# A change to a kernel

A Trainium2 kernel in raw Bass. Each change is traced through the code before it is run; then its result is given, and at the end why.

## The inputs

From the reference program:

~~~python
D_MODEL = 1024
BATCH = 1
SEQ = 256
DEPTH = 2
GRID_W = 64
CTX_LEN = 256
EPS = 1e-6
N_BRANCH = 4
BRANCH_W = 512
POOL_GROUPS = 4
POOL_GC = BRANCH_W // POOL_GROUPS
POOL_WINDOWS = (2, 4, 8, 16)
DIFF_HEADS = 4
DIFF_DH = 64
DIFF_DV = BRANCH_W // DIFF_HEADS
DIFF_QBLOCK = 128
ROPE_BASE = 10000.0
SGU_GROUPS = 4
SGU_GC = BRANCH_W // SGU_GROUPS
SGU_CHUNK = 128
NA_HEADS = 8
NA_DH = BRANCH_W // NA_HEADS
NA_WIN_R = 8
NA_WIN_C = 16
N_EXPERTS = 16
EC_CAPACITY = 2
D_EXPERT = 1024
COL_SIZES = (
    DIFF_HEADS * 2 * DIFF_DH,
    BRANCH_W,
    BRANCH_W,
    BRANCH_W,
    DIFF_HEADS * 2 * DIFF_DH,
    BRANCH_W,
    BRANCH_W,
    BRANCH_W,
    BRANCH_W,
    N_BRANCH * D_MODEL,
)
KV_COLS = sum(COL_SIZES[:4])
IN_COLS = sum(COL_SIZES)
kernel_name = "hybrid_gated_branch_dit_block"
_drawn_inputs = setup_inputs
def setup_inputs(seed: int = 0) -> dict:
    key = jax.random.key(seed)
    ks = jax.random.split(key, 24)
    nrm = lambda k, shape, s: jax.random.normal(k, shape, jnp.float32) * s
    D, L, E, F = D_MODEL, DEPTH, N_EXPERTS, D_EXPERT
    return {
        'x': nrm(ks[0], (BATCH, SEQ, D), 1.0),
        'c': nrm(ks[1], (BATCH, D), 1.0),
        'ctx': nrm(ks[2], (BATCH, CTX_LEN, D), 1.0),
        'c_ctx': nrm(ks[3], (D,), 1.0),
        'w_mod': nrm(ks[4], (L, D, 6 * D), 0.5 * D ** -0.5),
        'b_mod': nrm(ks[5], (L, 6 * D), 0.02),
        'norm1_g': 1.0 + nrm(ks[6], (L, D), 0.02),
        'norm2_g': 1.0 + nrm(ks[7], (L, D), 0.02),
        'w_in': nrm(ks[8], (L, D, IN_COLS), D ** -0.5),
        'pool_w': nrm(ks[9], (L, POOL_GROUPS, POOL_GC, POOL_GC), POOL_GC ** -0.5),
        'pool_scale': 1.0 + nrm(ks[10], (L, BRANCH_W), 0.1),
        'diff_lambda': nrm(ks[11], (L, 4, DIFF_DH), 0.1),
        'diff_subln_g': 1.0 + nrm(ks[12], (L, DIFF_DV), 0.02),
        'sgu_norm_g': 1.0 + nrm(ks[13], (L, BRANCH_W), 0.02),
        'sgu_w': nrm(ks[14], (L, SGU_GROUPS, SGU_CHUNK, SGU_CHUNK), SGU_CHUNK ** -0.5),
        'sgu_b': 1.0 + nrm(ks[15], (L, SGU_GROUPS, SGU_CHUNK), 0.1),
        'na_rpb': nrm(ks[16], (L, NA_HEADS, 2 * NA_WIN_R - 1, 2 * NA_WIN_C - 1), 0.1),
        'w_br': nrm(ks[17], (L, N_BRANCH, BRANCH_W, D), BRANCH_W ** -0.5),
        'w_out': nrm(ks[18], (L, D, D), D ** -0.5),
        'router_w': nrm(ks[19], (L, D, E), D ** -0.5),
        'moe_w1': nrm(ks[20], (L, E, D, F), D ** -0.5),
        'moe_w3': nrm(ks[21], (L, E, D, F), D ** -0.5),
        'moe_w2': nrm(ks[22], (L, E, F, D), F ** -0.5),
        'final_g': 1.0 + nrm(ks[23], (D,), 0.02),
    }
def setup_inputs(seed=0):
    import zlib
    import numpy as np
    out = dict(_drawn_inputs(seed))
    spreads = {}
    factors = {'norm1_g': 5.33,
     'norm2_g': 5.848,
     'diff_lambda': 3.451,
     'diff_subln_g': 8.0,
     'sgu_norm_g': 8.0,
     'sgu_b': 3.22,
     'na_rpb': 8.0,
     'final_g': 2.908}
    for name, (base, spread) in spreads.items():
        noise = np.random.default_rng([zlib.crc32(name.encode()), seed]).standard_normal(out[name].shape)
        drawn = base * np.exp(spread * noise) if base else spread * noise
        out[name] = __import__('jax').numpy.asarray(drawn.astype(out[name].dtype))
    for name, factor in factors.items():
        out[name] = (out[name] * factor).astype(out[name].dtype)
    return out
~~~

## The kernel

This version passes the check below. Parts that the changes do not touch are left out, as marked.

~~~python
import math
from contextlib import ExitStack
import numpy as np
import concourse.bass as bass
from concourse import mybir
D = 1024
T = 256
L = 2
GRID_W = 64
NBR = 4
E = 16
CAP = 2 * T // E
# ... lines 13 to 16 left out
KD = D // 128
MQ = 256
PQ = D // MQ
NEG = -1.0e30
NSLOT = 6
# ... lines 22 to 25 left out
PIECES = 4
GROUPS = [("su", "f", 3584), ("sv", "t", 4096), ("pz", "f", 3072), ("dk", "f", 0), ("dv", "t", 512),
          ("nk", "f", 1024), ("nv", "t", 1536), ("dq", "f", 2048), ("nq", "f", 2560)]
# ... lines 29 to 34 stand in the diff
MERGE_ORDER = (0, 2, 1, 3)
KV_CHUNKS = 4 * (1 + max(i for i, g in enumerate(GROUPS) if g[0] in KV))
C_ID, C_SELC = 0, 128
# ... lines 38 to 41 left out
C_IOTA, C_MASK = 1032, 1064
C_CNT = 1128
C_ALL = C_CNT + 4 * 16
# ... lines 45 to 48 left out
S_ALL = S_B + 4 * KD * L
def shape_constants():
# ... lines 51 to 65 left out
    col = 63 - p % 64
# ... lines 67 to 80 left out
        self.sem, self.per_layer = sem, per_layer
    def at(self, layer, count):
        return self.sem, sum(self.per_layer[:layer]) + count
# ... lines 84 to 92 left out
def w_units(l):
    units, later, nw, na, nt = [], [], 0, 0, 0
    for i, (name, kind, col) in enumerate(GROUPS):
        wide = name in KV or streams(l) == 2
        tiles = 4 if wide else 2
# ... lines 98 to 104 stand in the diff
                units.append(dict(kind="part", name=name, ch=ch, q=q, banks=[(nw + m) % 4 for m in range(tiles)]))
                if ch == 3:
                    for m in range(tiles):
# ... lines 108 to 124 left out
    return u["kind"] == "w" or (u["kind"] == "part" and u["ch"] < 3) or (u["kind"] == "tile" and u["last"])
# ... lines 126 to 130 left out
def tr_units(l):
    blocks = attention_blocks(l)
    nb = len(blocks)
    units = []
# ... lines 135 to 178 left out
    half, slots = NBR * KD // 2, attention_slots(l)
# ... lines 180 to 188 left out
    n, k, order = len(u["att"]), len(events), []
# ... lines 190 to 195 left out
def build(nc, A, out):
# ... lines 197 to 202 left out
    with ctx:
        def sb(name, shape, dt=f32, where=ctx):
            return where.enter_context(nc.sbuf_tensor(name, shape, dt))
        def signal(name, *per_layer):
            return Signal(ctx.enter_context(nc.semaphore(name)), list(per_layer))
        def counter(name):
            return ctx.enter_context(nc.semaphore(name))
        ring_par = sb("ring_par", [128, 8192])
        ring = ring_par[:, 0:NSLOT * 1024].rearrange("p (a b) -> p a b", a=NSLOT)
# ... lines 212 to 221 left out
        cst = sb("cst", [128, C_ALL])
        stay = sb("stay", [128, S_ALL])
        bm = sb("bm", [128, 2, MQ])
        small = sb("small", [128, 256])
        cond = sb("cond", [128, KD, 32])
        ones_of = sb("ones_of", [128, 2, 32])
        modp = sb("modp", [128, 2, MQ])
        modA = sb("modA", [128, 2, 2, KD])
        modB = sb("modB", [128, 2, 2, KD])
# ... lines 231 to 241 left out
            wr = sb("wr", [128, 2, 2, 1024], f32r, mixers)
            hTr = sb("hTr", [128, 2, KD, 2 * T], f32r, mixers)
# ... lines 244 to 246 left out
        PS = ctx.enter_context(nc.psum_tensor("PS", [128, 8, 512], f32))
# ... lines 248 to 315 left out
        half = small[:, 12:16]
# ... lines 317 to 327 left out
        at = work[:, 4:6, :]
# ... lines 329 to 331 left out
        NT = [2 * streams(l) for l in range(L)]
        norms = [(0, 0, 2), (0, 1, streams(0)), (1, 0, 2), (1, 1, streams(1)), (2, 0, 1)]
        loaded = [counter(f"slot_loaded{i}") for i in range(NSLOT)]
# ... lines 335 to 340 left out
        consts_loaded = counter("consts_loaded")
        x_loaded = counter("x_loaded")
        par_loaded = [counter(f"par_loaded{l}") for l in range(L)]
        bias_loaded = counter("bias_loaded")
# ... lines 345 to 350 stand in the diff
        MODS = [SUMMED[l] + len(late_mod(l)) for l in range(L)]
        MS = [MOD0 + MODS[0], MODS[1]]
        BY_Q, BY_N = [list(v) for v in zip(*[chunk_plan(l) for l in range(L)])]
        PLAN_Q, PLAN_N = [list(v) for v in zip(*[sum_plan(l) for l in range(L)])]
        mod_step = signal("mod_step", KD * (MOD0 + 1), KD)
        mod_taken = signal("mod_taken", *[KD * n for n in SUMMED])
        mod_total = signal("mod_total", *SUMMED)
        def first_summed(l):
            return MOD0 if l == 0 else 0
# ... lines 360 to 367 stand in the diff
        gate_store = nc.dram_tensor("gate_store", (L, 2, 2, PQ, MQ), f32).ap()
        gate_stored = signal("gate_stored", *[16 * 2 * streams(l) for l in range(L)])
# ... lines 370 to 384 left out
        tmp_act = signal("tmp_act", 4, 4)
        tmp_dve = signal("tmp_dve", 4, 4)
        h_hi = signal("h_hi", 8, 8)
        h_lo = signal("h_lo", 8, 8)
        w_hi = signal("w_hi", NC_ALL, NC_ALL)
        w_lo = signal("w_lo", NC_ALL, NC_ALL)
        chunk_sum = signal("chunk_sum", NC_ALL - 2, NC_ALL - 2)
        rw_scaled = signal("rw_scaled", 1, 1)
        WU = [w_units(l) for l in range(L)]
# ... lines 394 to 422 left out
        NM = NBR * KD
# ... lines 424 to 509 left out
        items, item_at = [], {}
        def item(kind, l, idx, release):
            item_at[kind, l, idx] = (len(items) % NSLOT, len(items) // NSLOT)
            items.append((kind, l, idx, release))
# ... lines 514 to 518 left out
            return (wbr_early if n < HALF else wbr_late)[:, n % 2, :, :]
        def mod_item(l, n, k):
            item("mod", l, KD * n + k, mod_step.at(l, step_of(l, n, k)))
# ... lines 522 to 533 stand in the diff
                item("chunk", l, NW + u["n"] + 2, w_lo.at(l, NW + u["n"] + 3))
                for n in branch_items(u["n"]):
                    item("br", l, n, projs.at(l, n + 1) if n < SPLIT else wbr_lo.at(l, n - SPLIT + 1))
# ... lines 537 to 542 left out
        def mod_of(l, n):
            if l == 0:
                if n < MOD0:
                    return 0, 1 - n
                n -= MOD0
# ... lines 548 to 559 stand in the diff
            return 5 if n == MS[l] - 1 else 7
        def logits_bank(l):
            return 2 if NT[l] == 4 else 4
# ... lines 563 to 579 left out
        def _(sync):
            w_mod_v = A["w_mod"].rearrange("l (k p) n -> l p k n", p=128)
# ... lines 582 to 584 left out
            def load_items(lo, hi):
                for n in range(lo, hi):
                    kind, l, idx, _ = items[n]
# ... lines 588 to 594 stand in the diff
                        src = A["w_br"][l, idx]
                        dst = dst[:, 0:512]
                    elif idx < NW + NM:
                        src = A["w_in"][l, idx]
                    else:
                        src = w_out_v[l, idx - NW - NM]
                    sync.dma_start(dst, src).then_inc(loaded[n % NSLOT], 16)
# ... lines 602 to 605 left out
            def load_late(l):
                sync.wait_ge(*projs.at(l, NM))
                ml, part = mod_of(l, MS[l] - 1)
                for k in range(NSLOT, KD):
                    sync.dma_start(late_w[:, k - NSLOT, :],
                                   w_mod_v[ml, :, k, part * D:(part + 1) * D]).then_inc(late_loaded[k - NSLOT], 16)
            def store_gates(l, n):
                ml, part = mod_of(l, n)
                sync.wait_ge(*mod_part.at(l, n + 1))
                for s in range(streams(ml)):
                    sync.dma_start(gate_store[ml, part // 3, s, :, :], modp[s::32, n % 2, :]).then_inc(gate_stored.sem, 16)
            def spread_gates(l, n):
                ml, part = mod_of(l, n)
                NS = streams(ml)
                sync.wait_ge(*gate_stored.at(l, 16 * NS * (1 + part // 3)))
# ... lines 621 to 631 left out
            for n, (kind, l, idx, _) in enumerate(items):
                if kind == "chunk" and idx == NW + 3:
                    gates_out[n] = (l, first_summed(l) + summed_mods(l).index((l, 2)))
                if kind == "chunk" and idx == NW + HALF + 7:
                    gates_back[n] = (l, first_summed(l) + summed_mods(l).index((l, 2)))
            sync.dma_start(stay[:, :], A["stay"]).then_inc(consts_loaded, 16)
# ... lines 638 to 644 stand in the diff
            sync.dma_start(bm[:, :, :], A["gate_bias"][0]).then_inc(gate_bias_loaded[0], 16)
            for l in range(L):
                end = max(n for n, it in enumerate(items) if it[1] == l) + 1
# ... lines 648 to 652 left out
                def load_slot(i, n, first, pieces=1, c=0):
                    _, s, turn = e_place(l, n, first)
                    width = 4 * D // pieces
                    cols_ = slice(c * width, (c + 1) * width)
                    if c:
                        sync.dma_start(espace[s][:, cols_], rows_of(i, n)[:, cols_]).then_inc(e_loaded[s], 16)
# ... lines 659 to 667 left out
                def load_extra(n, pieces=1, c=0):
                    e = n - ESLOT
                    width = 4 * D // pieces
                    cols_ = slice(c * width, (c + 1) * width)
# ... lines 672 to 679 left out
                def load_last():
                    for g0 in range(0, G, 2):
                        for hh in range(2):
                            for g in (g0, g0 + 1):
                                n = 5 * G + g
                                _, s, turn = e_place(l, n, False)
# ... lines 686 to 733 left out
        def _(pe):
            def mm(o, a, b, first, last):
                return nc.tensor.matmul(o, a, b, start=first, stop=last)
            def take(key):
                slot, use = item_at[key]
                pe.wait_ge(loaded[slot], 16 * (use + 1))
                return ring[:, slot, :]
            def three(o, wh, wl, ah, al, first, last, weights_move):
                if weights_move:
                    mm(o, ah, wh, first, False)
                    mm(o, ah, wl, False, False)
                    return mm(o, al, wh, False, last)
                mm(o, wh, ah, first, False)
                mm(o, wh, al, False, False)
                return mm(o, wl, ah, False, last)
            def mod_post(l, n):
                part = mod_of(l, n)[1]
                if part % 3 == 2:
                    return
                pe.wait_ge(*mod_part.at(l, n + 1))
                col = 256 + 32 * (part // 3) + 16 * (part % 3)
                turned = PS[:, 7, col:col + 16].rearrange("p (j c s) -> p c j s", j=PQ, c=2)
# ... lines 756 to 764 stand in the diff
                    w = take(("mod", l, KD * n + k))
                else:
                    pe.wait_ge(late_loaded[k - NSLOT], 16 * (l + 1))
                    w = late_w[:, k - NSLOT, :]
                if k == 0 and n:
                    pe.wait_ge(*mod_part.at(l, n))
                mod_products(l, n, cond[:, k, :], w, k == 0, k == KD - 1).then_inc(mod_step.sem, 1)
            def mod_products(l, n, stationary, w, first, last):
                o = PS[:, mod_bank(l, n), 0:MQ]
                by_fours = w.rearrange("q (a p b c) -> q a b p c", a=2, b=2, c=2)
                for j in range(PQ):
                    if mod_of(l, n)[1] in (3, 4):
                        dst = o[32 * j:32 * j + 32, :].rearrange("q (p c) -> q p c", c=2)
                        src = by_fours[:, j // 2, j % 2, :, :]
                    else:
                        dst, src = o[32 * j:32 * j + 32, :], w[:, j * MQ:(j + 1) * MQ]
                    i = nc.tensor.matmul(dst, stationary, src, start=first, stop=last,
                                         tile_position=(0, 32 * j), skip_group_check=True)
# ... lines 783 to 792 left out
            def mod_work(l, plan, u):
                sums, turns, _ = plan[l]
# ... lines 795 to 798 left out
            def transposes(l, banks):
                for s, kp in banks:
                    pe.wait_ge(*xn_ready.at(2 * l, 1 + max(tile_order(2 * l).index(2 * s + j) for j in range(2))))
                    for kk in range(2):
                        for j in range(2):
                            k = 2 * kp + kk
                            i = nc.tensor.transpose(PS[:, 4 * s + kp, kk * T + j * 128:kk * T + (j + 1) * 128],
                                                    xn[:, at_tile(2 * s + j), k * 128:(k + 1) * 128], ident)
                    i.then_inc(xt_ready.sem, 1)
            pe.wait_ge(consts_loaded, 32)
            pe.wait_ge(cond_ready, 2)
            pe.wait_ge(half_ready, 4)
# ... lines 811 to 855 stand in the diff
                        continue
                    if l and u["kind"] == "part" and u["q"] == 6:
                        transposes(l, tr_banks(l)[4:])
                    if u["kind"] in ("w", "part"):
                        mod_work(l, PLAN_Q, u["q"])
                    if u["kind"] == "part":
                        q = u["q"]
                        pe.wait_ge(*w_lo.at(l, q + 1))
                        for m, bank in enumerate(u["banks"]):
# ... lines 865 to 871 left out
                            if m == len(u["banks"]) - 1:
                                i.then_inc(chunk_sum.sem, 1)
                            elif u["ch"] == 3:
                                i.then_inc(tile_sum.sem, 1)
                        continue
# ... lines 877 to 886 stand in the diff
                            if q == 0 and k % 2 == 0:
                                pe.wait_ge(*h_lo.at(l, k // 2 + 1))
                            if l and q == 12 and k == 0:
                                pe.wait_ge(*h_lo.at(l, 8))
# ... lines 891 to 893 left out
                        i.then_inc(chunk_sum.sem, 1)
# ... lines 895 to 920 left out
                def score(b):
                    kind, s, qt, h = blocks[b]
                    q, k = (region["dq"], region["dk"]) if kind == "diff" else (region["nq"], region["nk"])
                    k0, nk = (0, 2 * T) if s == 0 else (T, T)
# ... lines 925 to 1115 left out
                W = G * CAP
# ... lines 1117 to 1220 left out
                if l == 0:
                    when(combT_ready, 1, 1, NP[l] - 1)
                    for j in range(2):
                        for h in range(2):
                            when(y_ready, 2, h + 1, NP[l] - 1)
                            for st in range(2):
                                rows = slice(st * W, (st + 1) * W)
# ... lines 1228 to 1233 left out
        @block.scalar
        def _(act):
            act.wait_ge(consts_loaded, 32)
# ... lines 1237 to 1244 stand in the diff
                if j >= 2:
                    act.wait_ge(*chunk_sum.at(l, j - 1))
                nc.scalar.activation(wr[:, j % 2, 0, :], ring[:, slot, :], ACT.Copy).then_inc(w_hi.sem, 1)
# ... lines 1248 to 1261 left out
            def part_high(l, t):
                    if t % 2:
                        act.wait_ge(*tmp_dve.at(l, t // 2 + 1))
                    else:
                        act.wait_ge(*tmp_act.at(l, t // 2 + 1))
                    s, kp, _ = mod_pairs(l)[t]
                    nc.scalar.activation(stream_of(l, 0, slice(2 * kp, 2 * kp + 2), s),
                                         htmp[:, t % 4, :].rearrange("p (k t) -> p k t", k=2), ACT.Copy)\
                        .then_inc(h_hi.sem, 1)
            def part_modulated(l, t):
                    s, kp, turned = mod_pairs(l)[t]
                    act.wait_ge(*xt_ready.at(l, turned + 1))
                    if t >= 4:
                        act.wait_ge(*h_lo.at(l, t - 3))
                    for kk in range(2):
                        k = 2 * kp + kk
                        ins = nc.scalar.activation(htmp[:, t % 4, kk * T:(kk + 1) * T],
                                                   PS[:, 4 * s + kp, kk * T:(kk + 1) * T],
                                                   ACT.Identity, bias=modB[:, 0, s, k:k + 1],
# ... lines 1281 to 1296 stand in the diff
                elif q in (6, 8):
                    part_modulated(l, q - 2)
                elif q in (7, 9):
                    part_high(l, q - 3)
                    part_high(l, q - 2)
            act.wait_ge(x_loaded, 32)
            for l in range(L):
# ... lines 1304 to 1310 stand in the diff
                act.wait_ge(*lam_prod.at(l, 1))
                nc.scalar.activation(lam[:, 2:4], lam[:, 0:2], ACT.Exp).then_inc(lam_exp.sem, 1)
                units, counts = WU[l]
                n_aux = 0
                for u in units:
# ... lines 1316 to 1322 left out
                    bank = PS[:, u["bank"], :]
# ... lines 1324 to 1329 left out
                    if u["kind"] == "tile":
                        act.wait_ge(*(chunk_sum.at(l, u["q"] + 1) if u["last"] else tile_sum.at(l, u["sums"])))
# ... lines 1332 to 1347 left out
                def attention(i_):
                    for u in tr:
                        if u["slot"] == i_ and u["kind"] == "o":
                            _, s, qt, _ = blocks[4 * u["g"]]
# ... lines 1352 to 1512 left out
        def _(pool):
            steps = [0]
            def step(ins):
                steps[0] += 1
                ins.then_inc(pool_step, 1)
                pool.wait_ge(pool_step, steps[0])
# ... lines 1519 to 1523 left out
            def roots(nn, *which):
                for s in which:
                    pool.wait_ge(*mean_done.at(nn, s + 1))
                    c = norm_pair(nn, s)
                    pool.tensor_tensor(rstd[:, c], ms[:, c], half[:, 0:2], ALU.pow).then_inc(rstd_done.sem, 1)
            def norm_roots(nn, n_streams):
                for s in range(n_streams):
                    pool.wait_ge(*sq_done.at(nn, 2 * s + 2))
                    c = norm_pair(nn, s)
                    inverse_root(ss[:, c], ms[:, c], rstd[:, c], 2, 1.0 / D, rstd_done.sem)
            pool.memset(cond[:, :, :], 0.0).then_inc(cond_ready, 1)
            pool.memset(half, -0.5).then_inc(half_ready, 1)
# ... lines 1536 to 1540 left out
            for l in range(L):
                NS = streams(l)
                tok = NS * T
                if l:
                    pool.wait_ge(extra_used, sum(EXTRA[:l]))
                    pool.dma_start(par[:, :], A["par"][l]).then_inc(par_loaded[l], 16)
                    if late_mod(l - 1):
                        pool.wait_ge(*mod_part.at(l - 1, MS[l - 1]))
# ... lines 1549 to 1564 stand in the diff
                inverse_root(vmv[:, 0:2 * NS, 1], vms, vrstd, 2 * NS, 1.0, v_rstd.sem)
                n = last_of(WU[l][0], "pz", "w")
                pool.wait_ge(*w_act.at(l, n["act"]))
# ... lines 1568 to 1595 left out
                for h in range(8):
                    th = tb[:, 6 * h:6 * h + 6, :]
                    ins = pool.tensor_tensor(th, th, cst[:, C_MASK:C_MASK + GRID_W].unsqueeze(1).broadcast_to([128, 6, GRID_W]),
                                             ALU.add)
                ins.then_inc(bias_masked.sem, 1)
                for g in range(NG[l] // 2):
                    pool.wait_ge(*o_mean.at(l, g + 1))
                    pool.tensor_tensor(orstd, oms, half, ALU.pow).then_inc(o_rstd.sem, 1)
                for c in POOL_ADDS[l]:
# ... lines 1605 to 1607 left out
                    pool.tensor_tensor(xs_, xs_, mix_tmp(c), ALU.add).then_inc(mix_x_pool.sem, 1)
                norm_roots(2 * l + 1, NS)
            for m in range(2):
                pool.wait_ge(*mean_done.at(4, m + 1))
                pool.tensor_tensor(rstd[:, m:m + 1], ms[:, m:m + 1], half[:, 0:1], ALU.pow).then_inc(rstd_done.sem, 1)
        @block.vector
        def _(dve):
            steps = [0]
            def step(ins):
                steps[0] += 1
# ... lines 1618 to 1624 stand in the diff
                nc.vector.tensor_tensor(wr[:, j % 2, 1, :], ring[:, slot, :], wr[:, j % 2, 0, :].bitcast(f32),
                                        ALU.subtract).then_inc(w_lo.sem, 1)
            def accumulate(l, a, k):
                key = ("mod", l, KD * (first_summed(l) + a) + k)
                slot, use = item_at[key]
                dve.wait_ge(loaded[slot], 16 * (use + 1))
# ... lines 1631 to 1644 left out
            def mod_work(l, plan, u):
                sums, _, cols = plan[l]
                if u in sums:
# ... lines 1648 to 1654 stand in the diff
                    dve.wait_ge(*mod_total.at(l, n - first_summed(l) + 1))
                else:
                    dve.wait_ge(*mod_step.at(l, step_of(l, n, KD - 1)))
                if l == 0 and n == MS[l] - 2:
                    dve.wait_ge(*gate_stored.at(l, 16 * NGS[l]))
                if part % 3 < 2:
                    nc.vector.tensor_copy(modp[:, n % 2, :], PS[:, mod_bank(l, n), 0:MQ]).then_inc(mod_part.sem, 1)
                    return
                dve.wait_ge(gate_bias_loaded[l], 16)
                nc.vector.tensor_tensor(modp[:, n % 2, :], PS[:, mod_bank(l, n), 0:MQ], bm[:, part // 3, :], ALU.add)\
                    .then_inc(mod_part.sem, 1)
# ... lines 1666 to 1688 stand in the diff
                nc.vector.tensor_scalar(ms[:, c], ss[:, c], 1.0 / D, EPS, ALU.mult, ALU.add).then_inc(mean_done.sem, 1)
            def normalise(nn, s, which=(0, 1)):
                dve.wait_ge(*rstd_done.at(nn, s + 1))
# ... lines 1692 to 1695 left out
            def part_low(l, t):
                    s, kp, _ = mod_pairs(l)[t]
                    dve.wait_ge(*h_hi.at(l, t + 1))
                    nc.vector.tensor_tensor(stream_of(l, 1, slice(2 * kp, 2 * kp + 2), s),
                                            htmp[:, t % 4, :].rearrange("p (k t) -> p k t", k=2),
                                            stream_of(l, 0, slice(2 * kp, 2 * kp + 2), s).bitcast(f32),
                                            ALU.subtract).then_inc(h_lo.sem, 1)
            def part_modulated(l, t):
                    s, kp, turned = mod_pairs(l)[t]
                    dve.wait_ge(*xt_ready.at(l, turned + 1))
                    if t >= 4:
                        dve.wait_ge(*h_lo.at(l, t - 3))
                    for kk in range(2):
                        k = 2 * kp + kk
                        ins = nc.vector.tensor_scalar(htmp[:, t % 4, kk * T:(kk + 1) * T],
                                                      PS[:, 4 * s + kp, kk * T:(kk + 1) * T],
                                                      modA[:, 0, s, k:k + 1], modB[:, 0, s, k:k + 1],
                                                      ALU.mult, ALU.add)
# ... lines 1714 to 1728 stand in the diff
                        part_low(l, t - 2)
                    part_low(l, t - 1)
                part_low(l, upto - 1)
            def add_last(l, places):
                for s, j, h in places:
                    dve.wait_ge(*comb_sum.at(l, 2 * NT[l] * (NP[l] - 1) + 4 * j + 2 * h + s + 1))
                    xs_ = x[:, 2 * s + j, h * 512:(h + 1) * 512]
                    nc.vector.tensor_tensor(xs_, xs_, PS[:, last_bank(j, h, s), :], ALU.add).then_inc(comb_x.sem, 1)
# ... lines 1737 to 1747 left out
            dve.wait_ge(cond_ready, 2)
            dve.wait_ge(x_loaded, 32)
            mean_square(0, 0)
# ... lines 1751 to 1762 stand in the diff
                lam_init = 0.8 - 0.6 * math.exp(-0.3 * l)
                if l:
                    add_last(l - 1, ((0, 0, 0), (0, 0, 1), (0, 1, 0), (0, 1, 1), (1, 0, 0), (1, 0, 1)))
                    mean_square(2 * l, 0)
                    add_last(l - 1, ((1, 1, 0),))
                    normalise(2 * l, 0)
# ... lines 1769 to 1776 stand in the diff
                lt = modp[:, 0, 0:128].rearrange("p (a c) -> p a c", a=2)
                step(nc.vector.tensor_tensor(lt, lp[:, :, 0, :], lp[:, :, 1, :], ALU.mult))
# ... lines 1779 to 1785 left out
                units, counts = WU[l]
                n_aux = 0
                sv_last = last_of(units, "sv", "tile")
                for u in units:
# ... lines 1790 to 1797 left out
                    if u.get("by") == "dve":
                        bank = PS[:, u["bank"], :]
                        if u["kind"] == "rope":
                            dve.wait_ge(*aux_sum.at(l, n_aux))
                            two = region[u["name"]][:, 2 * u["pair"]:2 * u["pair"] + 2, 0:T]
                            turned = work[:, 4, :].rearrange("p (a b) -> p a b", a=2)
# ... lines 1804 to 1821 left out
                            if u["kind"] == "tile":
# ... lines 1823 to 2026 left out
                RE = NS * E
# ... lines 2028 to 2142 left out
    rows = w.reshape(L, KD, 128, -1).transpose(0, 2, 1, 3)
    blocks = np.empty((L, NW + NBR * KD, 128, KD * 128), np.float32)
    for q in range(NW):
        _, form, c = GROUPS[q // 4]
        ch = q % 4
# ... lines 2148 to 2157 left out
    rows = w.reshape(L, NBR, 4, 128, KD, 128)[:, list(MERGE_ORDER)]
# ... lines 2159 to 2169 left out
    wide = lambda v: np.broadcast_to(v.reshape(1, -1), (128, v.size))
    par = np.zeros((L, 128, P_ALL), np.float32)
    stay = np.zeros((128, S_ALL), np.float32)
# ... lines 2173 to 2183 left out
        for n, part in enumerate((0, 1, 3, 4)):
# ... lines 2185 to 2188 left out
    for n, part in enumerate((2, 5)):
# ... lines 2190 to 2195 left out
    d.update(w_in=input_blocks(a["w_in"]), w_br=branch_blocks(a["w_br"]), na_rpb=position_bias(a["na_rpb"]))
    d.update(par=par, stay=stay, cst=shape_constants(), gate_bias=gate_bias, final_g=np.ascontiguousarray(wide(a["final_g"])))
# ... lines 2198 to 2209 left out
~~~

## The check

Each version is built for the chip and then run in the instruction-level simulator with its race detector on. The run must end, and the outputs must be finite and agree with the reference within bounds. A version can fail by a data race, a semaphore race, a deadlock, NaN or inf, wrong values, a read of memory that it has not written, or a refusal by the build. The simulator fills memory that was never written with NaN and refuses most reads of bytes that still belong to an earlier tile.

## Change 1, to the kernel above

~~~diff
--- before.py
+++ after.py
@@ -29,6 +29,7 @@
 KV = ("dk", "dv", "nk", "nv")
 GATE_COL = 4608
 AUX = ("rope", "f", "pool")
+OPEN, OPEN_BANKS = 4, (0, 4, 1, 5)
 POOL_AFTER = (("dq", 2), ("dq", 3), ("nq", 0), ("nq", 1))
 NW = 4 * len(GROUPS)
 NC_ALL = NW + NBR * KD + KD
@@ -98,7 +99,8 @@
         for ch in range(4):
             q = 4 * i + ch
             if kind == "f":
-                units.append(dict(kind="w", name=name, ch=ch, q=q, tokens=2 * T if wide else T, bank=nw % 4,
+                units.append(dict(kind="w", name=name, ch=ch, q=q, tokens=2 * T if wide else T,
+                                  bank=OPEN_BANKS[q] if l == 0 and q < OPEN else nw % 4,
                                   by="act" if name == "su" or q % 2 else "dve"))
                 nw += 1
             else:
@@ -345,6 +347,10 @@
         gate_bias_loaded = [counter(f"gate_bias_loaded{l}") for l in range(L)]
         bias_masked = signal("bias_masked", 1, 1)
         half_ready = counter("half_ready")
+        open_part = counter("open_part")
+        open_cols = counter("open_cols")
+        open_ready = counter("open_ready")
+        open_sum = counter("open_sum")
         cond_ready = counter("cond_ready")
         MOD0 = 2
         SUMMED = [len(summed_mods(l)) for l in range(L)]
@@ -360,8 +366,7 @@
         def step_of(l, n, k):
             return KD * (n if l == 0 and n < MOD0 else first_summed(l)) + k + 1
         mod_part = signal("mod_part", *MS)
-        mod_cols = signal("mod_cols", 3, 1)
-        scale_cols = counter("scale_cols")
+        mod_cols = signal("mod_cols", 2, 1)
         mod_ready = signal("mod_ready", 3, 1)
         MODULATED = [(0, 1), (0, 3), (0, 2), (1, 1)]
         NGD = [32 * streams(l) for l in range(L)]
@@ -522,12 +527,22 @@
         def summed_items(l, chunks):
             for a, k in chunks:
                 item("mod", l, KD * (first_summed(l) + a) + k, mod_taken.at(l, KD * a + k + 1))
-        for n in range(MOD0):
-            for k in range(KD):
-                mod_item(0, n, k)
+        HALF_MODS = MOD0 * KD // 2
+        def open_mods(half):
+            for n in range(HALF_MODS):
+                item("open_mod", 0, half * HALF_MODS + n, mod_step.at(0, half * HALF_MODS + n + 1))
+        def open_weights(half):
+            for pair in range(OPEN // 2):
+                item("open_w", 0, 2 * half + pair, w_lo.at(0, 2 * half + pair + 1))
+        open_mods(0)
+        open_weights(0)
+        open_mods(1)
+        open_weights(1)
+        opened = len(items)
         for l in range(L):
             for q in range(NW + 2):
-                item("chunk", l, q, w_lo.at(l, q + 1))
+                if l or q >= OPEN:
+                    item("chunk", l, q, w_lo.at(l, q + 1))
                 summed_items(l, BY_Q[l].get(q - 2, ()))
             done = first_summed(l)
             for u in MERGE[l]:
@@ -548,12 +563,15 @@
             return (summed_mods(l) + late_mod(l))[n]
         block = ctx.enter_context(nc.Block())
         def tr_banks(l):
+            if l == 0:
+                return [(s, kp) for half in range(2) for s in range(2) for kp in (2 * half, 2 * half + 1)]
             return [(s, kp) for s in range(2) for kp in range(4)]
         def mod_pairs(l):
             order = tr_banks(l)
+            if l == 0:
+                return [(s, kp, order.index((s, kp))) for kp in range(4) for s in range(2)]
             if l:
                 return [(s, kp, n) for n, (s, kp) in enumerate(order)]
-            return [(s, kp, order.index((s, kp))) for kp in range(4) for s in range(2)]
         def mod_bank(l, n):
             if l == 0 and n < MOD0:
                 return 6
@@ -588,7 +606,16 @@
                     if n >= NSLOT:
                         sync.wait_ge(*items[n - NSLOT][3])
                     dst = ring[:, n % NSLOT, :]
-                    if kind == "mod":
+                    if kind == "open_mod":
+                        half, part, kp = idx // HALF_MODS, 1 - idx % HALF_MODS // 4, idx % 4
+                        dst = dst.rearrange("p (k n) -> p k n", k=2)
+                        c = part * D + half * 512
+                        src = w_mod_v[0, :, 2 * kp:2 * kp + 2, c:c + 512]
+                    elif kind == "open_w":
+                        half, pair = idx // 2, idx % 2
+                        dst = dst.rearrange("p (q n) -> p q n", q=2)
+                        src = A["w_in"][0, 2 * pair:2 * pair + 2, :, half * 512:(half + 1) * 512].rearrange("q p n -> p q n")
+                    elif kind == "mod":
                         ml, part = mod_of(l, idx // KD)
                         src = w_mod_v[ml, :, idx % KD, part * D:(part + 1) * D]
                     elif kind == "br":
@@ -638,7 +665,7 @@
             sync.dma_start(cst[:, 0:C_FIRST], A["cst"][:, 0:C_FIRST]).then_inc(consts_loaded, 16)
             sync.dma_start(x[:, 0:2, :], A["x"].rearrange("o (m p) d -> p (o m) d", p=128)).then_inc(x_loaded, 16)
             sync.dma_start(x[:, 2:4, :], A["ctx"].rearrange("o (m p) d -> p (o m) d", p=128)).then_inc(x_loaded, 16)
-            at_item = KD * MOD0 + 2
+            at_item = opened
             load_items(0, at_item)
             sync.dma_start(par[:, :], A["par"][0]).then_inc(par_loaded[0], 16)
             sync.dma_start(cst[:, C_FIRST:], A["cst"][:, C_FIRST:]).then_inc(consts_loaded, 16)
@@ -756,9 +783,7 @@
                 for c in range(2):
                     half_row = modp[:, n % 2, c::2] if part > 2 else modp[:, n % 2, c * 128:(c + 1) * 128]
                     i = mm(turned[:, c, :, :], half_row, cst[:, C_SELC:C_SELC + 8], True, True)
-                if l == 0 and n == 0:
-                    i.then_inc(scale_cols, 1)
-                elif part % 3 == 1 or (l == 0 and n < MOD0):
+                if part % 3 == 1:
                     i.then_inc(mod_cols.sem, 1)
             def mod_chunk(l, n, k):
                 if ("mod", l, KD * n + k) in item_at:
@@ -811,45 +836,87 @@
             def keep_warm(n, bank):
                 for _ in range(n):
                     mm(PS[:, bank, 0:128], ident, ident, True, True)
-            for k in range(KD):
-                mod_chunk(0, 0, k)
-                if k > 2:
-                    transposes(0, tr_banks(0)[k - 3:k - 2])
-            mod_chunk(0, 1, 0)
-            mod_post(0, 0)
-            for k in range(1, KD):
-                keep_warm(2, 5)
-                mod_chunk(0, 1, k)
-            transposes(0, tr_banks(0)[5:6])
-            mod_post(0, 1)
-            keep_warm(4, 6)
+            def open_mod(i):
+                half, n, kp = i // HALF_MODS, i % HALF_MODS // 4, i % 4
+                w = take(("open_mod", 0, i)).rearrange("p (k n) -> p k n", k=2)
+                for kk in range(2):
+                    k = 2 * kp + kk
+                    for jj in range(2):
+                        j = 2 * half + jj
+                        o = PS[32 * j:32 * j + 32, 6, n * MQ:(n + 1) * MQ]
+                        ins = nc.tensor.matmul(o, cond[:, k, :], w[:, kk, jj * MQ:(jj + 1) * MQ], start=(k == 0),
+                                               stop=(k == KD - 1), tile_position=(0, 32 * j), skip_group_check=True)
+                ins.then_inc(mod_step.sem, 1)
+            def open_post(half, n):
+                if half == 0:
+                    pe.wait_ge(open_part, n + 1)
+                else:
+                    pe.wait_ge(*mod_part.at(0, n + 1))
+                col = 256 + 16 * (1 - n)
+                rows = slice(64 * half, 64 * half + 64)
+                turned = PS[:, 7, col:col + 16].rearrange("p (j c s) -> p c j s", j=PQ, c=2)[:, :, 2 * half:2 * half + 2, :]
+                for c in range(2):
+                    i = mm(turned[:, c, :, :], modp[rows, n, c * 128:(c + 1) * 128],
+                           cst[rows, C_SELC + 4 * half:C_SELC + 4 * half + 4], True, True)
+                i.then_inc(open_cols, 1)
+            def open_chunk(c, kp):
+                half = kp // 2
+                pe.wait_ge(*w_lo.at(0, 2 * half + c // 2 + 1))
+                pe.wait_ge(*h_lo.at(0, 2 * kp + 2))
+                for k in (2 * kp, 2 * kp + 1):
+                    cols_ = slice(512 * (c // 2) + k % 4 * 128, 512 * (c // 2) + (k % 4 + 1) * 128)
+                    i = three(PS[:, OPEN_BANKS[c], :], wr[:, c % 2, 0, cols_], wr[:, c % 2, 1, cols_],
+                              hTr[:, 0, k, :], hTr[:, 1, k, :], k == 0, k == KD - 1, False)
+                if kp == 3:
+                    i.then_inc(chunk_sum.sem, 1)
+                elif kp == 1 and c % 2:
+                    i.then_inc(open_sum, 1)
+            for i in range(HALF_MODS):
+                if i > 3:
+                    keep_warm(2, 7)
+                open_mod(i)
+                if 3 <= i <= 6:
+                    transposes(0, tr_banks(0)[i - 3:i - 2])
+                if i == 5:
+                    open_post(0, 0)
+            open_post(0, 1)
+            transposes(0, tr_banks(0)[4:6])
+            pe.wait_ge(*tmp_act.at(0, 1))
+            keep_warm(8, 7)
+            for i in (0, 1, 2):
+                open_mod(HALF_MODS + i)
+                keep_warm(2, 7)
+            open_chunk(0, 0)
+            open_mod(HALF_MODS + 3)
+            open_chunk(1, 0)
+            open_mod(HALF_MODS + 4)
+            open_chunk(0, 1)
+            open_post(1, 0)
+            open_mod(HALF_MODS + 5)
+            open_chunk(1, 1)
+            open_mod(HALF_MODS + 6)
+            open_mod(HALF_MODS + 7)
+            open_chunk(2, 0)
+            open_post(1, 1)
+            transposes(0, tr_banks(0)[6:7])
+            open_chunk(2, 1)
             pe.wait_ge(*mod_ready.at(0, 1))
+            transposes(0, tr_banks(0)[7:])
+            open_chunk(3, 0)
+            open_chunk(3, 1)
+            for c, kp in ((0, 2), (1, 2), (0, 3), (1, 3), (2, 2), (2, 3), (3, 2), (3, 3)):
+                open_chunk(c, kp)
             for l in range(L):
                 NS = streams(l)
                 tok = NS * T
-                transposes(l, tr_banks(l)[6:] if l == 0 else tr_banks(l)[:4])
+                if l:
+                    transposes(l, tr_banks(l)[:4])
                 units, counts = WU[l]
                 held = {}
                 def free(bank):
                     if bank in held:
                         o = held[bank]
                         pe.wait_ge(*own(o, w_act, w_dve).at(l, o["nth"]))
-                def first_chunks(*us):
-                    pe.wait_ge(*tmp_act.at(0, 1))
-                    keep_warm(8, 0)
-                    for c, kp in ((0, 0), (0, 1), (1, 0), (0, 2), (1, 1), (0, 3), (1, 2), (1, 3)):
-                        if kp == 0:
-                            pe.wait_ge(*w_lo.at(0, c + 1))
-                        if c == 0:
-                            pe.wait_ge(*h_lo.at(0, 2 * kp + 2))
-                        for k in (2 * kp, 2 * kp + 1):
-                            i = three(PS[:, us[c]["bank"], 0:us[c]["tokens"]], wr[:, c, 0, k * 128:(k + 1) * 128],
-                                      wr[:, c, 1, k * 128:(k + 1) * 128], hTr[:, 0, k, 0:us[c]["tokens"]],
-                                      hTr[:, 1, k, 0:us[c]["tokens"]], k == 0, k == KD - 1, False)
-                        if kp == 3:
-                            i.then_inc(chunk_sum.sem, 1)
-                        if (c, kp) == (0, 0):
-                            keep_warm(4, 4)
                 for u in units:
                     if u["kind"] == "tile":
                         held[u["bank"]] = u
@@ -877,10 +944,9 @@
                     free(u["bank"])
                     held[u["bank"]] = u
                     bank = PS[:, u["bank"], :]
-                    if u["kind"] == "w" and l == 0 and u["q"] < 2:
-                        if u["q"] == 0:
-                            first_chunks(u, units[1])
-                    elif u["kind"] == "w":
+                    if u["kind"] == "w" and l == 0 and u["q"] < OPEN:
+                        continue
+                    if u["kind"] == "w":
                         q = u["q"]
                         pe.wait_ge(*w_lo.at(l, q + 1))
                         for k in range(KD):
@@ -1237,8 +1303,15 @@
             act.wait_ge(cond_ready, 1)
             nc.scalar.activation(cond[:, :, 0:2], stay[:, S_C:S_C + 16].rearrange("p (s k) -> p k s", s=2),
                                  ACT.Silu).then_inc(cond_ready, 1)
+            def open_high(i):
+                slot, use = item_at["open_w", 0, i]
+                act.wait_ge(loaded[slot], 16 * (use + 1))
+                if i > 1:
+                    act.wait_ge(open_sum, i - 1)
+                nc.scalar.activation(wr[:, :, 0, i % 2 * 512:i % 2 * 512 + 512],
+                                     ring[:, slot, :].rearrange("p (q n) -> p q n", q=2), ACT.Copy).then_inc(w_hi.sem, 1)
             def high(l, j):
-                if j >= NC_ALL:
+                if j >= NC_ALL or (l == 0 and j < OPEN):
                     return
                 slot, use = item_at["chunk", l, j]
                 act.wait_ge(loaded[slot], 16 * (use + 1))
@@ -1281,16 +1354,27 @@
                                                    scale=modA[:, 0, s, k:k + 1])
                     ins.then_inc(tmp_act.sem, 1)
             def modulate(l, upto):
+                if l == 0:
+                    for half in range(2):
+                        open_high(2 * half)
+                        if half == 0:
+                            open_high(1)
+                            act.wait_ge(open_ready, 1)
+                        else:
+                            act.wait_ge(*mod_ready.at(*MODULATED[l]))
+                        for t in (4 * half, 4 * half + 2):
+                            part_modulated(l, t)
+                            part_high(l, t)
+                            part_high(l, t + 1)
+                    open_high(3)
+                    return
                 act.wait_ge(*mod_ready.at(*MODULATED[l]))
                 for t in range(0, upto, 2):
                     part_modulated(l, t)
-                    if t and l:
+                    if t:
                         part_high(l, t - 1)
                     part_high(l, t)
-                    if l == 0:
-                        part_high(l, t + 1)
-                if l:
-                    part_high(l, upto - 1)
+                part_high(l, upto - 1)
             def context_step(l, q):
                 if q in (0, 1):
                     squares(2 * l, l - 1, q + 2, q + 3)
@@ -1304,7 +1388,8 @@
                 NS = streams(l)
                 tok = NS * T
                 squares(2 * l, l - 1 if l else None, 0, 2 if l else 4)
-                high(l, 0)
+                if l:
+                    high(l, 0)
                 modulate(l, 4 if l else 8)
                 if l:
                     high(l, 1)
@@ -1549,16 +1634,12 @@
                     pool.dma_start(bm[:, :, :], A["gate_bias"][l]).then_inc(gate_bias_loaded[l], 16)
                 if l == 0:
                     roots(2 * l, 0, 1)
-                    slot0, _ = item_at["chunk", 0, 0]
-                    slot1, use = item_at["chunk", 0, 1]
-                    pool.wait_ge(*w_hi.at(0, 1))
-                    pool.tensor_tensor(wr[:, 0, 1, :], ring[:, slot0, :], wr[:, 0, 0, :].bitcast(f32), ALU.subtract)\
-                        .then_inc(w_lo.sem, 1)
-                    pool.wait_ge(loaded[slot1], 16 * (use + 1))
-                    pool.tensor_copy(wr[:, 1, 0, :], ring[:, slot1, :]).then_inc(w_hi.sem, 1)
-                    pool.wait_ge(*w_hi.at(0, 2))
-                    pool.tensor_tensor(wr[:, 1, 1, :], ring[:, slot1, :], wr[:, 1, 0, :].bitcast(f32), ALU.subtract)\
-                        .then_inc(w_lo.sem, 1)
+                    for i in range(OPEN):
+                        slot, _ = item_at["open_w", 0, i]
+                        cols_ = slice(i % 2 * 512, i % 2 * 512 + 512)
+                        pool.wait_ge(*w_hi.at(0, i + 1))
+                        pool.tensor_tensor(wr[:, :, 1, cols_], ring[:, slot, :].rearrange("p (q n) -> p q n", q=2),
+                                           wr[:, :, 0, cols_].bitcast(f32), ALU.subtract).then_inc(w_lo.sem, 1)
                 else:
                     roots(2 * l, 0, 1)
                 pool.wait_ge(*v_stats.at(l, 1))
@@ -1618,7 +1699,7 @@
                 ins.then_inc(dve_step, 1)
                 dve.wait_ge(dve_step, steps[0])
             def low(l, j):
-                if j >= NC_ALL:
+                if j >= NC_ALL or (l == 0 and j < OPEN):
                     return
                 slot, _ = item_at["chunk", l, j]
                 dve.wait_ge(*w_hi.at(l, j + 1))
@@ -1648,7 +1729,7 @@
                     mod_out(l, first_summed(l) + sums[u])
                 if u in cols:
                     ml, part = summed_mods(l)[cols[u]]
-                    mod_columns(l, ml, part // 3, (2 if part > 2 else 3) if l == 0 else 1)
+                    mod_columns(l, ml, part // 3, (1 if part > 2 else 2) if l == 0 else 1)
             def mod_out(l, n):
                 part = mod_of(l, n)[1]
                 if first_summed(l) <= n < MS[l] - 1:
@@ -1666,23 +1747,24 @@
             def turned_columns(norm, a):
                 c = 256 + 32 * norm + 16 * a
                 return PS[:, 7, c:c + 16].rearrange("p (k s) -> p s k", s=2)
-            def scale_columns(ml, norm):
+            def scale_columns(ml, norm, ks=slice(0, KD)):
+                nk = ks.stop - ks.start
                 g0 = (S_N1 if norm == 0 else S_N2) + KD * ml
                 b = S_B + KD * (4 * ml + 2 * norm + 1)
-                step(nc.vector.scalar_tensor_tensor(out=modA[:, norm, :, :], in0=turned_columns(norm, 1), scalar=1.0,
-                                                    in1=stay[:, b:b + KD].unsqueeze(1).broadcast_to([128, 2, KD]),
+                step(nc.vector.scalar_tensor_tensor(out=modA[:, norm, :, ks], in0=turned_columns(norm, 1)[:, :, ks], scalar=1.0,
+                                                    in1=stay[:, b:b + KD][:, ks].unsqueeze(1).broadcast_to([128, 2, nk]),
                                                     op0=ALU.add, op1=ALU.add))
                 for s in range(2):
-                    step(nc.vector.tensor_tensor(modA[:, norm, s, :], modA[:, norm, s, :], stay[:, g0:g0 + KD], ALU.mult))
-            def shift_columns(ml, norm):
+                    step(nc.vector.tensor_tensor(modA[:, norm, s, ks], modA[:, norm, s, ks], stay[:, g0:g0 + KD][:, ks], ALU.mult))
+            def shift_columns(ml, norm, ks=slice(0, KD)):
                 b = S_B + KD * (4 * ml + 2 * norm)
-                nc.vector.tensor_tensor(modB[:, norm, :, :], turned_columns(norm, 0),
-                                        stay[:, b:b + KD].unsqueeze(1).broadcast_to([128, 2, KD]), ALU.add)\
-                    .then_inc(mod_ready.sem, 1)
+                return nc.vector.tensor_tensor(modB[:, norm, :, ks], turned_columns(norm, 0)[:, :, ks],
+                                               stay[:, b:b + KD][:, ks].unsqueeze(1)
+                                               .broadcast_to([128, 2, ks.stop - ks.start]), ALU.add)
             def mod_columns(l, ml, norm, sec):
                 dve.wait_ge(*mod_cols.at(l, sec))
                 scale_columns(ml, norm)
-                shift_columns(ml, norm)
+                shift_columns(ml, norm).then_inc(mod_ready.sem, 1)
             def mean_square(nn, s):
                 dve.wait_ge(*sq_done.at(nn, 2 * s + 2))
                 c = norm_pair(nn, s)
@@ -1714,15 +1796,6 @@
                     ins.then_inc(tmp_dve.sem, 1)
             def modulate(l, upto):
                 dve.wait_ge(*mod_ready.at(*MODULATED[l]))
-                if l == 0:
-                    part_modulated(l, 1)
-                    for t in range(3, upto, 2):
-                        part_modulated(l, t)
-                        part_low(l, t - 3)
-                        part_low(l, t - 2)
-                    part_low(l, upto - 2)
-                    part_low(l, upto - 1)
-                    return
                 for t in range(1, upto, 2):
                     part_modulated(l, t)
                     if t > 1:
@@ -1751,12 +1824,30 @@
             normalise(0, 0)
             mean_square(0, 1)
             normalise(0, 1)
-            mod_out(0, 0)
-            dve.wait_ge(scale_cols, 1)
-            scale_columns(0, 0)
-            mod_out(0, 1)
-            dve.wait_ge(*mod_cols.at(0, 1))
-            shift_columns(0, 0)
+            for half in range(2):
+                rows, ks = slice(64 * half, 64 * half + 64), slice(4 * half, 4 * half + 4)
+                for n in range(MOD0):
+                    dve.wait_ge(*mod_step.at(0, half * HALF_MODS + 4 * n + 4))
+                    i = nc.vector.tensor_copy(modp[rows, n, :], PS[rows, 6, n * MQ:(n + 1) * MQ])
+                    if half == 0:
+                        i.then_inc(open_part, 1)
+                    else:
+                        i.then_inc(mod_part.sem, 1)
+                    dve.wait_ge(open_cols, 2 * half + n + 1)
+                    if n == 0:
+                        scale_columns(0, 0, ks)
+                    elif half == 0:
+                        shift_columns(0, 0, ks).then_inc(open_ready, 1)
+                    else:
+                        shift_columns(0, 0, ks).then_inc(mod_ready.sem, 1)
+                if half == 0:
+                    dve.wait_ge(open_ready, 1)
+                else:
+                    dve.wait_ge(*mod_ready.at(0, 1))
+                part_modulated(0, 4 * half + 1)
+                part_modulated(0, 4 * half + 3)
+                for t in range(4 * half, 4 * half + 4):
+                    part_low(0, t)
             for l in range(L):
                 NS = streams(l)
                 tok = NS * T
@@ -1769,8 +1860,8 @@
                     add_last(l - 1, ((1, 1, 1),))
                 if l:
                     low(l, 0)
-                modulate(l, 4 if l else 8)
                 if l:
+                    modulate(l, 4)
                     low(l, 1)
                 dve.wait_ge(par_loaded[l], 16)
                 lp = par[:, P_LAM:P_LAM + 256].rearrange("p (a b c) -> p a b c", a=2, b=2)
~~~

### Trace

1. The diff, hunk by hunk.
   - Constants: `OPEN = 4`, `OPEN_BANKS = (0, 4, 1, 5)`.
   - `w_units`: the banks of chunks q 0..3 in layer 0.
   - Semaphores: `open_part`, `open_cols`, `open_ready` and `open_sum` are new; `mod_cols` goes from 3 to 2; `scale_cols` is removed.
   - Items: 16 `mod` and 4 `chunk` items become 16 `open_mod` and 4 `open_w`.
   - `tr_banks(0)` and `mod_pairs(0)`: new order.
   - Sync: new load sources; `at_item` is 20 instead of 18.
   - PE: `mod_post` increments, and a new opening using bank 6, bank 7, the `OPEN_BANKS` and transpose banks 0..7.
   - ACT: `open_high`, a guard in `high`, `modulate`.
   - Pool: four low parts. DVE: a guard in `low`, column slices, halves of the opening.

2. Ring items. The order is mods 0..7 (items 0–7), w 0,1 (8,9), mods 8..15 (10–17), w 2,3 (18,19). Slots are n % 6, so w0 is slot 2, w1 slot 3, w2 slot 0, w3 slot 1. Releases: `open_mod` i gives `mod_step` i+1, matching one increment per `open_mod`. The `mod_step` layer-0 total is KD*(MOD0+1) = 24; 16 opening steps plus 8 late ones remain, and `step_of` for n = 2 starts at 17. `open_w` releases at `w_lo` 1..4, and Pool increments in that order. The total `w_lo` after opening is 4, so chunk 4 continues at 5. Counts agree.

3. Load shapes. `open_mod` places [128, 2, 512] from `w_mod_v[0, :, 2kp:2kp+2, c:c+512]`, 1024 columns. `open_w` takes two 512-column halves of blocks 2*pair and 2*pair+1: columns half*512 hold k = 4*half..4*half+3. In `open_chunk`, `cols_` is 512*(c//2) + (k%4)*128 and the buffer is c%2. For c = 2, kp = 2, k = 4: column 512, buffer 0, holding pair 1, half 1 after item i = 3. ACT writes column `i % 2 * 512`, with i = 2*half + pair, so i%2 = pair. The layout closes.

4. Reuse of `wr`. w2 overwrites columns 0..511 of both buffers after `open_sum` 1, posted on chunk 1 at kp 1; chunk 0 at kp 0,1 precedes it on PE. w3 waits `open_sum` 2, posted by chunk 3 kp 1. Matmuls complete in program order by the Trainium skill's TensorE page. Pool's low write waits `w_hi` i+1, which follows ACT's wait, so the low half is also free. Then layer-0 chunk 4 needs `high(0, 4)`: j >= 2 waits `chunk_sum` at j-1 = 3. That would write `wr[:, 0]` while chunk 3 reads `wr[:, 1]`. But chunk 2 reads buffer 0 and finishes as the third `chunk_sum`: final order is (0,3), (1,3), (2,3), (3,3), so count 3 means chunks 0..2 are done. Buffer 0 is free. Chunk 5 waits count 4 and writes buffer 1. Closed.

5. PE order against the bank map. Transposes put (s, kp) in bank 4s+kp. New order: (0,0),(0,1),(1,0),(1,1),(0,2),(0,3),(1,2),(1,3): banks 0,1,4,5,2,3,6,7. Chunk 0 writes bank 0, chunk 1 bank 4, chunk 2 bank 1, chunk 3 bank 5. Before chunk 0 overwrites bank 0, the reader is the ACT `part_modulated(0, 0)`; chunk 0 waits `h_lo` 2, which follows both t = 0 and t = 1 (t = 1 is bank 4, read by DVE). Chunk 2 starts at `open_chunk(2, 0)` and chunk 3 at `open_chunk(3, 0)`, and of `h_lo` each waits only for 2. However, `open_chunk(0, 1)` and `(1, 1)` came first and waited `h_lo` 4, covering t = 2 (bank 1) and t = 3 (bank 5). PE is in order, so this closes.

6. Banks 6 and 7. Transpose index 6 is (1,2), bank 6, and modulation accumulates in bank 6. `transposes(0, tr_banks(0)[6:7])` follows `open_post(1, 1)`, which waits `mod_part` 2, after DVE's copies from bank 6. Closed. Index 7, bank 7, follows `mod_ready` 1, after the column reads of bank 7. `keep_warm` writes `PS[:, 7, 0:128]`, while DVE reads columns 256.. of bank 7 in `scale_columns`. Does a warm matmul coincide with those reads?

7. First half in detail. PE at i = 4..7 issues `keep_warm(2, 7)` before `open_mod(i)`; `open_post(0, 0)` occurs after `open_mod(5)`, posting `open_cols` 1. DVE then runs `scale_columns(0, 0, ks)`, whose first instruction reads bank 7 columns 272..287, with no signal back to PE. PE proceeds to i = 6: `keep_warm(2, 7)` writes bank 7, columns 0..127, in all four quadrants. Nothing orders that against DVE's read: `open_mod(6)` is after the warm matmuls, and PE's only intermediate waits are the load of item 6 and `xn_ready`. Is there a wait before `keep_warm` at i = 6? After `open_post(0, 0)` at i = 5 the loop goes straight on to `keep_warm(2, 7)`.

8. Is that the hardware hazard? The Trainium skill's PSUM page says TensorE write and VectorE read of one bank × quadrant at once collide, also at disjoint columns, and that it must be guarded by bank × quadrant. Here `open_cols` 1 releases DVE just as PE streams the two warm matmuls of 128 fp32 columns, then two more at i = 7, and `open_post(0, 1)` writes the same bank with a wait on `open_part` 2. That wait follows the scale read in DVE order, so `open_post(0, 1)` itself is safe; the warm matmuls are not.

9. Other places of the same kind. After `open_post(0, 1)` comes `transposes(0, tr_banks(0)[4:6])`, then `tmp_act` 1, which needs `open_ready` 1, so the `keep_warm(8, 7)` is after DVE's `shift_columns`. The later `keep_warm(2, 7)` runs before `open_post(1, 0)`, with no reader of bank 7. `open_mod` writes bank 6 in rows of `half`: at i = 4..7 it writes rows 0..63, n = 1, columns 256..511, while DVE copies `PS[rows, 6, 0:256]` once `mod_step` reaches 4. Same bank 6, same quadrants 0 and 1, disjoint columns. PE meets `keep_warm`, then `open_mod(4)`, with no wait on `open_part` before it; only `take` of slot 4. So a second unguarded pair stands there. In the earlier kernel `mod_chunk` has `if k == 0 and n: pe.wait_ge(*mod_part.at(l, n))`, which is exactly this guard; `open_mod` lacks it. The second half repeats it: `open_mod(HALF_MODS + 4)` follows `open_chunk(1, 0)` with no `open_part` or `mod_part` wait, against the DVE copy released at `mod_step` 12.

10. Accumulation bits. `open_mod` for n = 1 starts with `start=True` in bank 6, clearing the bits of the rows' quadrants after n = 0 is complete; data remains. No partial sum is lost. `open_post` uses rows 64*half as K with start partition 64*half, and its matching `cst[rows, C_SELC + 4*half ...]`: both operands start at the same partition, legal. The four selected columns fit `turned[:, c, :, :]` of 2 × 2.

11. Deadlock look. DVE waits `open_cols` 1 while PE posts it after `open_mod(5)`, which needs loads only; mods 0..7 need `mod_step` 1 and 2 for slots 0 and 1. ACT's `open_high(1)` precedes `open_ready`, needing item 9 only, released by `mod_step` 4. `open_high(2)` waits `open_sum` 1, after chunk 1 kp 1, which needs `h_lo` 4 from DVE's first half. No cycle appears in the printed lines.

12. Weighing. Values, counts and layouts hold. Bank 6 between `open_mod(4)` and the n = 0 copy, and bank 7 between `keep_warm` at i = 6 and the scale read, have no ordering wait, in every build. The race detector covers PSUM bank conflicts, so the forecast is a data race, reported first on bank 6. The remaining doubt is whether disjoint columns in one bank are reported by the detector.

Verdict before the run: it fails with a data race (chance of passing: 15 in 100).

### Result

The version failed with a data race.

~~~text
PsumBankConflict: PSUM bank conflict (core 0): PE WRITE(PS) and the earlier DVE READ(PS) both use PSUM bank 6, partitions 0-31, and nothing orders them: the earlier instruction is DVE instruction #7 and engine PE is only synchronized with DVE instructions through #3.
Prior Instruction I-10940 : DVE TensorCopy wait:S[mod_step]>=4 out=[dt.float32@modp_set:[[512, 64], [1, 256]]] in=[dt.float32@PS_set+3072:[[4096, 64], [1, 256]]]  update:S[open_part]++1
Current Instruction I-1116 :  PE Matmult wait:S[slot_loaded4]>=16 out=[dt.float32@PS_set+3328:[[4096, 32], [1, 256]]] in=[dt.float32@ring_par_set+4096:[[8192, 128], [1, 256]], dt.float32@cond_set:[[256, 128], [1, 32]]] start_tensor_calc=True stop_tensor_calc=False tile_size=(128, 32) tile_position=(0, 0) 
~~~

## Trying a fix

Step 9 found this fault: `open_mod(4)` is the PE write, and the `open_part` copy released at `mod_step` 4 is DVE read #7, on bank 6, partitions 0-31. A wait on that copy must precede each half's n = 1 products. Step 7's warm matmuls need another bank after `open_post(0, 0)`.

~~~diff
--- before.py
+++ after.py
@@ -840,4 +840,9 @@
                 half, n, kp = i // HALF_MODS, i % HALF_MODS // 4, i % 4
                 w = take(("open_mod", 0, i)).rearrange("p (k n) -> p k n", k=2)
+                if n == 1 and kp == 0:
+                    if half == 0:
+                        pe.wait_ge(open_part, 1)
+                    else:
+                        pe.wait_ge(*mod_part.at(0, 1))
                 for kk in range(2):
                     k = 2 * kp + kk
@@ -874,5 +879,5 @@
             for i in range(HALF_MODS):
                 if i > 3:
-                    keep_warm(2, 7)
+                    keep_warm(2, 7 if i < 6 else 3)
                 open_mod(i)
                 if 3 <= i <= 6:
~~~

Both bank 6 copies now precede the next products in their quadrants. Bank 3 is free at i = 6 and 7: its transpose comes later, and its reader waits for that. The copies need only `mod_step` 4 and 12, already posted, and the second also needs the first-half transposes, already issued, so no cycle appears. Counts do not change. The main risk is a conflict in left-out unit or bank code that the first report hid. Chance of passing: 77 in 100.

The patched version passed the check.

The pass shows that no fault that the check reports remains; no hunk was run alone, and the patched version was not run on a chip. The patch cures both pairs, giving up the overlap of each n = 0 copy with the next products. "need only `mod_step` 4 and 12" is false: both copies also follow the `normalise` calls in DVE's order, and the second also follows DVE's `open_cols` 2 wait and its `h_hi` waits in `part_low`. None of these depends on a PE instruction after the new waits, so there is still no cycle. "must precede" is too strong: separate banks would serve. The same holds for "need another bank": a wait would serve.

## Why change 1 failed

The rule comes from the message and the Trainium skill's PSUM page: a TensorE write and a VectorE read of one bank and quadrant that nothing orders can conflict even at disjoint columns. By that page colliding reads mostly return wrong data and the run ends with status 1004, so on a chip the copied values could be wrong. Before the change, `pe.wait_ge(*mod_part.at(l, n))` at k = 0 of the second part kept its products behind the copy of the first part.

The trace in hindsight. The forecast was right, by the reported cause. Step 9 decided it: it found the unguarded pair in bank 6 and named the dropped guard. The result settles the doubt in step 12: disjoint columns of one bank are reported. Step 7 is false in "reads bank 7 columns 272..287": with `ks` = 0..3 the first-half read covers 272..279, which leaves the conflict unchanged. Step 1 is also wrong that `mod_pairs(0)` has a new order: its sequence of (s, kp) is the same as before, and only the transpose indices it takes from `tr_banks(0)` change. Step 11 is false in "needs loads only": before `open_mod(5)` PE also passes the `xn_ready` waits of the transposes at i = 3 and 4. DVE reaches `xn_ready` before its first copy, so this makes no cycle.

The bank 7 pair of steps 7 and 8, and the second-half repeat on `open_mod(HALF_MODS + 4)`, follow from the printed code, but no run shows them: the check stopped at the first pair, and the patched version mends all of them together. That values hold, in step 12, also rested on the contents of `cst` at `C_SELC`, which are left out; the pass of the patched version bears it out.

To carry over. When two accumulations that had separate turns are put side by side in one PSUM bank and quadrant, look for the wait that keeps TensorE from writing the second while another engine copies out the first; disjoint columns do not replace it.
